# A change to a kernel

A Trainium2 kernel in raw Bass. Each change is traced through the code before it is run; then its result is given, and at the end why.

## The inputs

From the reference program:

~~~python
D_MODEL = 1024
BATCH = 1
SEQ = 256
DEPTH = 2
N_A_LAYERS = DEPTH // 2
N_B_LAYERS = DEPTH - N_A_LAYERS
HG_HEADS = 8
HG_DK = D_MODEL // HG_HEADS
HG_DV = D_MODEL // HG_HEADS
HG_CHUNK = 32
SW_Q_HEADS = 16
SW_KV_HEADS = 4
SW_HEAD_DIM = D_MODEL // SW_Q_HEADS
SW_GROUP = SW_Q_HEADS // SW_KV_HEADS
SW_WINDOW = 128
ROPE_THETA = 500000.0
ROPE_DIMS = SW_HEAD_DIM // 4
PEER_HEADS = 8
PEER_NKEYS = 128
PEER_EXPERTS = PEER_NKEYS * PEER_NKEYS
PEER_QDIM = 256
PEER_HALF = PEER_QDIM // 2
PEER_TOPK = 16
PEER_TOKEN_BLOCK = 128
DN_ALPHA = (2.0 * DEPTH) ** 0.25
DN_BETA = (8.0 * DEPTH) ** -0.25
LN_EPS = 1e-5
RMS_EPS = 1e-6
kernel_name = "yoco_hgrn2_swa_sink_peer_deepnorm"
F32 = jnp.float32
_drawn_inputs = setup_inputs
def setup_inputs(seed: int = 0) -> dict:
    key = jax.random.key(seed)
    ks = jax.random.split(key, 20)
    D = D_MODEL
    HGW = HG_HEADS * HG_DK
    nrm = jax.random.normal
    x = nrm(ks[0], (BATCH, SEQ, D), F32)
    positions = (jnp.arange(SEQ, dtype=jnp.int32)[None, :]
                 + jax.random.randint(ks[1], (BATCH, 1), 0, SEQ, dtype=jnp.int32))
    col_scale = jnp.concatenate([jnp.ones((2 * HGW,), F32), DN_BETA * jnp.ones((HGW,), F32),
                                 jnp.ones((HGW,), F32)]) * (D ** -0.5)
    hg_w_in = nrm(ks[2], (N_A_LAYERS, D, 4 * HGW), F32) * col_scale
    hg_lb = 0.1 * nrm(ks[3], (N_A_LAYERS + 1, HGW), F32)
    hg_norm_w = 1.0 + 0.02 * nrm(ks[4], (N_A_LAYERS, HG_HEADS * HG_DV), F32)
    hg_w_o = nrm(ks[5], (N_A_LAYERS, HG_HEADS * HG_DV, D), F32) * ((HG_HEADS * HG_DV) ** -0.5) * DN_BETA
    sw_w_q = nrm(ks[6], (N_B_LAYERS, D, SW_Q_HEADS * SW_HEAD_DIM), F32) * (D ** -0.5)
    sw_sinks = 0.5 * nrm(ks[7], (N_B_LAYERS, SW_Q_HEADS), F32)
    sw_w_o = nrm(ks[8], (N_B_LAYERS, SW_Q_HEADS * SW_HEAD_DIM, D), F32) * ((SW_Q_HEADS * SW_HEAD_DIM) ** -0.5) * DN_BETA
    kvw = SW_KV_HEADS * SW_HEAD_DIM
    w_kv = jnp.concatenate([nrm(ks[9], (D, kvw), F32) * (D ** -0.5),
                            nrm(ks[10], (D, kvw), F32) * (D ** -0.5) * DN_BETA], axis=1)
    peer_w_q = nrm(ks[11], (DEPTH, D, PEER_HEADS * PEER_QDIM), F32) * (D ** -0.5)
    peer_sub_keys = nrm(ks[12], (DEPTH, PEER_HEADS, 2, PEER_NKEYS, PEER_HALF), F32) * (PEER_HALF ** -0.5)
    peer_u = nrm(ks[13], (DEPTH, PEER_EXPERTS, D), F32) * (D ** -0.5)
    peer_v = nrm(ks[14], (DEPTH, PEER_EXPERTS, D), F32) * DN_BETA
    ln_mix_g = 1.0 + 0.02 * nrm(ks[15], (DEPTH, D), F32)
    ln_mix_b = 0.02 * nrm(ks[16], (DEPTH, D), F32)
    ln_ffn_g = 1.0 + 0.02 * nrm(ks[17], (DEPTH, D), F32)
    ln_ffn_b = 0.02 * nrm(ks[18], (DEPTH, D), F32)
    return {"x": x, "positions": positions, "hg_w_in": hg_w_in, "hg_lb": hg_lb,
            "hg_norm_w": hg_norm_w, "hg_w_o": hg_w_o, "sw_w_q": sw_w_q, "sw_sinks": sw_sinks,
            "sw_w_o": sw_w_o, "w_kv": w_kv, "peer_w_q": peer_w_q, "peer_sub_keys": peer_sub_keys,
            "peer_u": peer_u, "peer_v": peer_v, "ln_mix_g": ln_mix_g, "ln_mix_b": ln_mix_b,
            "ln_ffn_g": ln_ffn_g, "ln_ffn_b": ln_ffn_b}
def setup_inputs(seed=0):
    import zlib
    import numpy as np
    out = dict(_drawn_inputs(seed))
    spreads = {}
    factors = {'hg_lb': 2.963, 'sw_sinks': 29.238}
    for name, (base, spread) in spreads.items():
        noise = np.random.default_rng([zlib.crc32(name.encode()), seed]).standard_normal(out[name].shape)
        drawn = base * np.exp(spread * noise) if base else spread * noise
        out[name] = __import__('jax').numpy.asarray(drawn.astype(out[name].dtype))
    for name, factor in factors.items():
        out[name] = (out[name] * factor).astype(out[name].dtype)
    return out
~~~

## The kernel

This version passes the check below. Parts that the changes do not touch are left out, as marked.

~~~python
from contextlib import ExitStack
import numpy as np
import concourse.bass as bass
from concourse import mybir
F32 = mybir.dt.float32
F32R = mybir.dt.float32r
BF16 = mybir.dt.bfloat16
I32 = mybir.dt.int32
U32 = mybir.dt.uint32
ALU = mybir.AluOpType
ACT = mybir.ActivationFunctionType
AX = mybir.AxisListType.X
P = 128
D = 1024
SEQ = 256
TB = SEQ // P
DC = D // P
HEADS = 8
CHUNK = 32
NCH = SEQ // CHUNK
CPB = P // CHUNK
QH = 16
KVH = 4
GRP = QH // KVH
HD = D // QH
ROPE = HD // 4
HALF = ROPE // 2
THETA = 500000.0
TOPK = 16
NKEYS = 128
NHC = 2 * HEADS
DEPTH = 2
ALPHA = (2.0 * DEPTH) ** 0.25
LN_EPS = 1e-5
RMS_EPS = 1e-6
LOWEST = -3.0e38
TWO_PI = 6.283185307179586
# ... lines 38 to 40 left out
PI_IN = 3.1415925
ROUND = 12582912.0
UNIT = 1024
RAW = 4
RING = 4
AHEAD = 2
U_F = 0
U_Q = U_F + DC
U_I = U_Q + DC
U_G = U_I + DC
U_O0 = U_G + DC
U_PQ0 = U_O0 + DC
U_D0 = U_PQ0 + NHC
U_KV = U_D0 + 2 * NKEYS
U_WQ = U_KV + DC // 2
U_O1 = U_WQ + DC
U_PQ1 = U_O1 + DC
U_D1 = U_PQ1 + NHC
N_UNITS = U_D1 + 2 * NKEYS
U_PQ = (U_PQ0, U_PQ1)
U_D = (U_D0, U_D1)
TILES_LOOP = 4
TRIPS = (NKEYS - 4) // TILES_LOOP
OH = 8
QT = 512 // NKEYS
GATE_TRIPS = SEQ // (4 * QT)
STOP_UNITS = {1: U_PQ0 + 4, 2: U_KV + 4, 3: U_PQ1 + 4}
def head_at(j):
    return 2 * (j % 2) + j // 2
class Chain:
    def __init__(self, eng, sem):
        self.eng, self.sem, self.n, self.more = eng, sem, 0, 0
# ... lines 73 to 76 left out
    def enter(self, i, per_trip):
        self.start, self.per_trip, self.more = self.n, per_trip, i * per_trip
    def leave(self, trips):
        assert self.n - self.start == self.per_trip, (self.n - self.start, self.per_trip)
        self.n, self.more = self.start + self.per_trip * trips, 0
def build(nc, xT, positions, stream, keys, lb, norm_w, sinks, ln, out, stages=99):
    with ExitStack() as ctx:
        def sb(name, shape, dt=F32):
            return ctx.enter_context(nc.sbuf_tensor(name, shape, dt))
        def sem(name):
            return ctx.enter_context(nc.semaphore(name))
# ... lines 88 to 105 left out
        def overlaid(*groups):
            sizes = []
            keep = {}
            for g in groups:
                inner = ExitStack()
                for name, shape, dt in g:
                    keep[name] = inner.enter_context(nc.sbuf_tensor(name, shape, dt))
                sizes.append(sum(int(np.prod(s[1:])) * (2 if dt == BF16 else 4) for _, s, dt in g))
                inner.close()
            ctx.enter_context(nc.sbuf_tensor(f"room_{groups[0][0][0]}", [P, max(sizes) // 4], F32))
            return keep
# ... lines 117 to 128 left out
        onehot1, gelu_a = small["onehot1"], small["gelu_a"]
        w_full, w_hi, w_lo, ln_par = small["w_full"], small["w_hi"], small["w_lo"], small["ln_par"]
        big = overlaid(
            [("gates", [P, SEQ, NKEYS], F32)],
            [("fT", [P, HEADS, SEQ], F32), ("kT", [P, HEADS, SEQ], F32), ("decT", [P, HEADS, SEQ], F32),
             ("qT", [P, HEADS, SEQ], F32), ("klT", [P, HEADS, SEQ], F32), ("kl_row", [P, TB, D], F32),
             ("v_row", [P, TB, D], F32), ("g_row", [P, TB, D], F32), ("o_row", [P, TB, D], F32),
# ... lines 136 to 139 left out
             ("pos_i", [P, TB], I32), ("pos_f", [P, TB], F32), ("freq", [P, HALF], F32),
             ("ang", [P, TB, HALF], F32), ("rnd", [P, TB, HALF], F32), ("red", [P, TB, HALF], F32),
             ("ones_f", [P, P], F32)],
            [("h_row", [P, TB, D], F32), ("keys_t", [P, NHC, NKEYS], F32), ("q_t", [P, 2, SEQ], F32),
             ("sc", [P, 2, TB, NKEYS], F32), ("sc_cut", [P, TB, NKEYS], F32),
             ("idx_u", [P, TB, NHC, TOPK], U32),
             ("val", [P, TB, NHC, TOPK], F32), ("idx", [P, TB, NHC, TOPK], F32),
# ... lines 147 to 160 left out
        B = type("Big", (), big)
        h_row = B.h_row
        acc = ctx.enter_context(nc.psum_tensor("acc", [P, TB, D], F32))
        wk = ctx.enter_context(nc.psum_tensor("wk", [P, 4, 512], F32))
        raw_in = [sem(f"raw_in{i}") for i in range(RAW)]
        hi_ready, lo_ready, unit_done = sem("hi_ready"), sem("lo_ready"), sem("unit_done")
# ... lines 167 to 183 left out
        q_ready, sc_ready, sc_copied, sc_done = (
            sem("q_ready"), sem("sc_ready"), sem("sc_copied"), sem("sc_done"))
        gate_in, gate_exp, choice_ready, choice_turned, choice_read = (
            sem("gate_in"), sem("gate_exp"), sem("choice_ready"), sem("choice_turned"), sem("choice_read"))
        onehot1_ready, onehot2_ready = sem("onehot1_ready"), sem("onehot2_ready")
        weighted_pool, weighted_act = sem("weighted_pool"), sem("weighted_act")
        gate_mm, gate_read = sem("gate_mm"), sem("gate_read")
        act_ready, w_ready, tile_done = sem("act_ready"), sem("w_ready"), sem("tile_done")
        aq_read, akv_read, roped, a_turned, a_turn_read = (
            sem("aq_read"), sem("akv_read"), sem("roped"), sem("a_turned"), sem("a_turn_read"))
# ... lines 194 to 197 left out
        block = ctx.enter_context(nc.Block())
        def split_hi(act, c, i=0):
            if type(i) is int and c + RING * i >= N_UNITS:
                return
            act.wait_ge(raw_in[c % RAW], 16 * (c // RAW + 1) + 16 * i)
            if type(i) is not int or c >= RING:
                act.wait_ge(unit_done, c - RING + 1 + RING * i)
            act.activation(hi[:, c % RING, :], raw[:, c % RAW, :], ACT.Copy).then_inc(hi_ready, 1)
        def split_lo(eng, c, i=0):
            if type(i) is int and c + RING * i >= N_UNITS:
                return
            eng.wait_ge(hi_ready, c + 1 + RING * i)
            eng.tensor_tensor(lo[:, c % RING, :], raw[:, c % RAW, :], hi[:, c % RING, :].bitcast(F32),
                              ALU.subtract).then_inc(lo_ready, 1)
        @block.sync
        def _(sp):
# ... lines 214 to 216 left out
            with sp.Fori(1, n_units // RING) as i:
                for c in range(RING):
                    sp.wait_ge(lo_ready, c - RAW + 1 + RING * i)
                    sp.dma_start(raw[:, c % RAW, :], stream[bass.ds(c + RING * i, 1)].rearrange(
                        "o p f -> (o p) f")).then_inc(raw_in[c % RAW], 16)
            sp.wait_ge(row_ready, {1: 4, 2: 6, 3: 8}.get(stages, 10))
            sp.dma_start(out, h_row[:]).then_inc(stored, 16)
            sp.wait_ge(stored, 16)
        @block.gpsimd
        def _(pool):
# ... lines 227 to 249 left out
            def weigh_onehots(l):
                def step(c, i):
                    n = 4 * GATE_TRIPS * l + c
                    pool.wait_ge(onehot1_ready, 2 * GATE_TRIPS * l + c // 2 + 1 + 2 * i)
                    if n >= 4 or type(i) is not int:
                        pool.wait_ge(gate_mm, n - 3 + 4 * i)
                    gate = gateT[:, bass.ds(4 * QT * i + QT * c, QT)]
                    pool.tensor_tensor(
                        weighted[:, c],
                        onehot1[:, c // 2, :, c % 2 * QT:(c % 2 + 1) * QT].rearrange("p k t -> p t k"),
                        gate.unsqueeze(2).broadcast_to([P, QT, NKEYS]), ALU.mult).then_inc(
                        weighted_pool, 1)
                pool.wait_ge(choice_read, TB * (l + 1))
                for c in range(3):
                    step(c, 0)
                with pool.Fori(1, GATE_TRIPS) as i:
                    for c in range(3):
                        step(c, i)
            for k in range(min(2 * DEPTH, stages)):
                if k % 2 == 0:
                    pool.wait_ge(unit_done, (U_O0, U_O1)[k // 2] + 1)
                    pool.dma_start(B.keys_t[:], keys[k // 2]).then_inc(keys_in, 16)
                else:
                    pool.wait_ge(unit_done, U_D[k // 2] + 2 * NKEYS)
                for a in range(2):
                    pool.dma_start(ln_par[:, a, :], ln[k, a:a + 1, :].rearrange("a d -> (a d)")
                                   .partition_broadcast(P)).then_inc(par_in, 16)
                if k % 2 == 0 and stages > k + 1:
                    pool.wait_ge(lo_ready, U_PQ[k // 2] + AHEAD)
                    for u in range(U_PQ[k // 2], U_PQ[k // 2] + NHC):
                        split_lo(pool, u + AHEAD)
                    weigh_onehots(k // 2)
                if k == 1 and stages > 2:
                    own(pool.memset(B.bias_att[:], 0.0))
# ... lines 284 to 290 left out
        def _(pe):
            def col_unit(c, i, bank):
                pe.wait_ge(lo_ready, c + 1 + RING * i)
                s = c % RING
                for dc in range(DC):
                    wh, wl = hi[:, s, dc * P:(dc + 1) * P], lo[:, s, dc * P:(dc + 1) * P]
                    o = wk[:, bank, 0:SEQ]
                    pe.matmul(o, wh, hT_hi[:, dc, :], start=(dc == 0), stop=False)
                    pe.matmul(o, wh, hT_lo[:, dc, :], start=False, stop=False)
                    last = pe.matmul(o, wl, hT_hi[:, dc, :], start=False, stop=(dc == DC - 1))
                last.then_inc(unit_done, 1)
            def residual(tb):
                t = slice(tb * P, (tb + 1) * P)
                for dc in range(DC):
                    o = acc[:, tb, dc * P:(dc + 1) * P]
                    pe.matmul(o, hT_hi[:, dc, t], alpha_hi[:], start=(dc % 4 == 0), stop=False,
                              skip_group_check=True)
                    pe.matmul(o, hT_hi[:, dc, t], alpha_lo[:], start=False, stop=False,
                              skip_group_check=True)
                    pe.matmul(o, hT_lo[:, dc, t], alpha_hi[:], start=False, stop=False,
                              skip_group_check=True)
            def row_units(u, dsts, start=True):
                for k in range(4):
                    pe.wait_ge(lo_ready, u + k + 1)
                    s = (u + k) % RING
                    for j in range(2):
# ... lines 317 to 400 left out
            def scores(l, c, i):
                n = NHC * l + c
                pe.wait_ge(q_ready, n + 1 + 4 * i)
                if n >= 2 or type(i) is not int:
                    pe.wait_ge(sc_copied, n - 1 + 4 * i)
                key = B.keys_t[:, bass.ds(c + 4 * i, 1), :].rearrange("p o k -> p (o k)")
                for tb in range(TB):
                    t = slice(tb * P, (tb + 1) * P)
                    last = pe.matmul(wk[:, 2 + c % 2, t], B.q_t[:, c % 2, t], key, start=True, stop=True)
                last.then_inc(sc_ready, 1)
            def choice_step(l, c, i):
                n = NHC * l + c
                if n >= 2 or type(i) is not int:
                    pe.wait_ge(q_ready, n - 1 + 4 * i)
                col_unit(U_PQ[l] + c, i, c % 2)
                if c >= 1:
                    scores(l, c - 1, i)
            def peer(l):
# ... lines 419 to 422 left out
                with pe.Fori(1, 4) as i:
                    for c in range(4):
                        if c == 0:
                            pe.wait_ge(q_ready, NHC * l - 1 + 4 * i)
                            col_unit(U_PQ[l], i, 0)
                            scores(l, 3, i - 1)
                        else:
                            choice_step(l, c, i)
                scores(l, 3, 3)
                for tb in range(TB):
                    residual(tb)
                for tb in range(TB):
                    pe.wait_ge(choice_ready, TB * l + tb + 1)
                    if tb == 0:
                        pe.wait_ge(sc_copied, NHC * (l + 1))
                    for a, src in enumerate((B.gate[:, tb].rearrange("p h k -> p (h k)"),
                                             B.key_sel[:, tb, 0, :], B.key_sel[:, tb, 1, :])):
                        last = pe.transpose(wk[:, tb, a * P:(a + 1) * P], src, ident[:])
                    last.then_inc(choice_turned, 1)
                def gate_step(c, i):
                    n = 4 * GATE_TRIPS * l + c
                    pe.wait_ge(onehot2_ready, 2 * GATE_TRIPS * l + c // 2 + 1 + 2 * i)
                    if c < 3:
                        pe.wait_ge(weighted_pool, 3 * GATE_TRIPS * l + c + 1 + 3 * i)
                    else:
                        pe.wait_ge(weighted_act, GATE_TRIPS * l + 1 + i)
                    if n >= 4 or type(i) is not int:
                        pe.wait_ge(gate_read, n - 3 + 4 * i)
                    for b in range(QT):
                        last = pe.matmul(wk[:, c, b * P:(b + 1) * P], onehot2[:, c // 2, c % 2 * QT + b, :],
                                         weighted[:, c, b, :], start=True, stop=True)
                    last.then_inc(gate_mm, 1)
                pe.wait_ge(choice_read, TB * (l + 1))
                for c in range(4):
                    gate_step(c, 0)
                with pe.Fori(1, GATE_TRIPS) as i:
                    for c in range(4):
                        gate_step(c, i)
                def up(c, i, n):
                    if NKEYS * l + n >= 4:
                        pe.wait_ge(act_ready, NKEYS * l + n - 3)
                    col_unit(c, i, n % 4)
                def down(c, i, n, slot, final=False):
                    pe.wait_ge(lo_ready, c + 1 + RING * i)
                    pe.wait_ge(w_ready, NKEYS * l + n + 1)
                    s = c % RING
                    for tb in range(TB):
                        wh, wl = w_hi[:, slot, tb * P:(tb + 1) * P], w_lo[:, slot, tb * P:(tb + 1) * P]
                        for half in range(2):
                            f = slice(half * 512, (half + 1) * 512)
                            pe.matmul(acc[:, tb, f], wh, hi[:, s, f], start=False, stop=False,
                                      skip_group_check=True)
                            pe.matmul(acc[:, tb, f], wh, lo[:, s, f], start=False, stop=False,
                                      skip_group_check=True)
                            last = pe.matmul(acc[:, tb, f], wl, hi[:, s, f], start=False, stop=final,
                                             skip_group_check=True)
                    last.then_inc(unit_done, 1)
                u = U_D[l]
                pe.wait_ge(gate_read, 4 * GATE_TRIPS * (l + 1))
                up(u, 0, 0)
                up(u + 1, 0, 1)
                down(u + 2, 0, 0, 0)
                with pe.Fori(0, TRIPS) as i:
                    for b in range(TILES_LOOP):
                        n = 1 + b
                        c = u + 3 + 2 * b
                        pe.wait_ge(act_ready, max(NKEYS * l + n - 2, 1) + 4 * i)
                        col_unit(c, 2 * i, (n + 1) % 4)
                        down(c + 1, 2 * i, n + 4 * i, n % 2)
                n = NKEYS - 3
                c = u + 2 * n + 1
                for m in (n, n + 1):
                    up(c, 0, m + 1)
                    down(c + 1, 0, m, m % 2)
                    c += 2
                down(c, 0, NKEYS - 1, (NKEYS - 1) % 2, True)
            def attention():
# ... lines 500 to 578 left out
        def _(act):
# ... lines 580 to 590 left out
            def hgrn():
# ... lines 592 to 623 left out
                for g in range(4):
                    tb, half = divmod(g, 2)
                    act.wait_ge(kl_turned, g + 1)
                    act.activation(B.kl_row[:, tb, half * 512:(half + 1) * 512], wk[:, g, :],
                                   ACT.Copy).then_inc(kl_read, 1)
                for tb in range(TB):
                    act.wait_ge(o_sum, tb + 1)
                    act.activation(B.o_row[:, tb, :], acc[:, tb, :], ACT.Copy).then_inc(o_copied, 1)
                    act.wait_ge(o_sq, tb + 1)
                    act.activation(B.ssq[:, tb, :], B.ssq[:, tb, :], ACT.Sqrt).then_inc(o_rms, 1)
# ... lines 634 to 638 left out
            def peer(l):
                def q_step(c, i):
                    n = NHC * l + c
                    act.wait_ge(unit_done, U_PQ[l] + c + 1 + RING * i)
                    if n >= 2 or type(i) is not int:
                        act.wait_ge(sc_ready, n - 1 + 4 * i)
                    act.activation(B.q_t[:, c % 2, :], wk[:, c % 2, 0:SEQ], ACT.Copy).then_inc(
                        q_ready, 1)
                def s_step(c, i):
                    n = NHC * l + c
                    act.wait_ge(sc_ready, n + 1 + 4 * i)
                    if n >= 2 or type(i) is not int:
                        act.wait_ge(sc_done, n - 1 + 4 * i)
                    act.activation(B.sc[:, c % 2].rearrange("p b k -> p (b k)"),
                                   wk[:, 2 + c % 2, 0:SEQ], ACT.Copy).then_inc(sc_copied, 1)
                for c in range(4):
                    split_hi(act, U_PQ[l] + c + AHEAD)
# ... lines 656 to 658 left out
                with act.Fori(1, 4) as i:
                    for c in range(4):
                        split_hi(act, U_PQ[l] + c + AHEAD, i)
                        if c == 0:
                            act.wait_ge(unit_done, U_PQ[l] + 1 + RING * i)
                            act.wait_ge(sc_ready, NHC * l - 1 + 4 * i)
                            act.activation(B.q_t[:, 0, :], wk[:, 0, 0:SEQ], ACT.Copy).then_inc(
                                q_ready, 1)
                            s_step(3, i - 1)
                        else:
                            q_step(c, i)
                            s_step(c - 1, i)
                s_step(3, 3)
                for tb in range(TB):
                    act.wait_ge(gate_in, TB * l + tb + 1)
                    act.activation(B.gate[:, tb], B.gate[:, tb], ACT.Exp).then_inc(gate_exp, 1)
                for tb in range(TB):
# ... lines 676 to 678 left out
                    act.activation(key1T[:, t], wk[:, tb, P:2 * P], ACT.Copy)
                    act.activation(key2T[:, t], wk[:, tb, 2 * P:3 * P], ACT.Copy).then_inc(choice_read, 1)
                def gate_trip(i):
                    n = 4 * GATE_TRIPS * l
                    act.wait_ge(onehot1_ready, 2 * GATE_TRIPS * l + 2 + 2 * i)
                    if l > 0 or type(i) is not int:
                        act.wait_ge(gate_mm, n + 4 * i)
                    for b in range(QT):
                        last = act.activation(weighted[:, 3, b, :], onehot1[:, 1, :, QT + b], ACT.Copy,
                                              scale=gateT[:, bass.ds(4 * QT * i + 3 * QT + b, 1)])
                    last.then_inc(weighted_act, 1)
                    for c in range(4):
                        act.wait_ge(gate_mm, n + c + 1 + 4 * i)
                        act.activation(B.gates[:, bass.ds(4 * QT * i + QT * c, QT), :].rearrange(
                            "p t k -> p (t k)"), wk[:, c, :], ACT.Copy).then_inc(gate_read, 1)
                gate_trip(0)
                with act.Fori(1, GATE_TRIPS) as i:
                    gate_trip(i)
                def gelu(n, i, c, ci):
                    act.wait_ge(unit_done, c + 1 + RING * ci)
                    if NKEYS * l + n >= 2:
                        act.wait_ge(w_ready, NKEYS * l + n - 1 + 4 * i)
                    act.activation(gelu_a[:, n % 2, :], wk[:, n % 4, 0:SEQ], ACT.Gelu).then_inc(
                        act_ready, 1)
                u = U_D[l]
                split_hi(act, u + 2)
                gelu(0, 0, u, 0)
                split_hi(act, u + 3)
                split_hi(act, u + 4)
                with act.Fori(0, TRIPS) as i:
                    for b in range(TILES_LOOP):
                        n, c = 1 + b, u + 3 + 2 * b
                        if b == 0:
                            act.wait_ge(unit_done, u + 2 + 8 * i)
                            act.wait_ge(w_ready, NKEYS * l + 1 + 4 * i)
                            act.activation(gelu_a[:, 1, :], wk[:, 1, 0:SEQ], ACT.Gelu).then_inc(
                                act_ready, 1)
                        else:
                            gelu(n, i, c - 2, 2 * i)
                        split_hi(act, c + 2, 2 * i)
                        split_hi(act, c + 3, 2 * i)
                c = u + 2 * (NKEYS - 3) + 1
                for n in range(NKEYS - 3, NKEYS):
                    gelu(n, 0, c - 2, 0)
                    split_hi(act, c + 2)
# ... lines 724 to 727 left out
            def attention():
                for u in range(U_KV, U_KV + 4):
                    split_hi(act, u + AHEAD)
                act.wait_ge(unit_done, U_KV + 4)
                act.activation(B.kv_row[:].rearrange("p b s f -> p b (s f)"), wk[:, 0:2, :],
                               ACT.Copy).then_inc(akv_read, 1)
                for g in range(2):
                    for k in range(4):
                        split_hi(act, U_WQ + 4 * g + k + AHEAD)
                    act.wait_ge(unit_done, U_WQ + 4 * g + 4)
                    act.activation(B.q_row[:, :, g * 512:(g + 1) * 512],
                                   wk[:, 2 - 2 * g:4 - 2 * g, :], ACT.Copy).then_inc(aq_read, 1)
                for tb in range(TB):
                    for half in range(3):
                        g = 3 * tb + half
                        act.wait_ge(a_turned, g + 1)
                        dst = (B.aqT[:, 4 * half:4 * half + 4, tb * P:(tb + 1) * P] if half < 2
                               else B.k2T[:, :, tb * P:(tb + 1) * P])
                        act.activation(dst, wk[:, g % 4, :].rearrange("p (b t) -> p b t", b=4),
                                       ACT.Copy).then_inc(a_turn_read, 1)
                for n in range(TB * KVH):
                    tb, kv = divmod(n, KVH)
                    first = 0 if tb else P
                    act.wait_ge(shifted, n + 1)
                    if n >= 2:
                        act.wait_ge(p_turned, n - 1)
                    for j in range(GRP):
                        act.activation(B.prob[:, n % 2, j, first:], B.logit[:, n % 2, j, first:], ACT.Exp,
                                       bias=B.nmax[:, n % 2, j:j + 1],
                                       accum_out=B.rsum[:, n % 2, j:j + 1])
                    last = act.activation(B.sexp[:, n % 2, :], B.sexp[:, n % 2, :], ACT.Exp)
                    last.then_inc(probs, 1)
                turn_step(3)
                for u in range(U_O1, U_O1 + DC):
                    split_hi(act, u + AHEAD)
                norm_step(2)
                turn_step(4)
# ... lines 765 to 773 left out
        def _(dve):
# ... lines 775 to 784 left out
            def layer_norm(k, u_last):
                dve.wait_ge(unit_done, u_last + 1)
                for tb in range(TB):
                    dve.bn_stats(stats[:, tb, 0, :], acc[:, tb, 0:512])
                    own(dve.bn_stats(stats[:, tb, 1, :], acc[:, tb, 512:1024]))
                    own(dve.bn_aggr(mean_var[:, tb, :], stats[:, tb].rearrange("p a b -> p (a b)")))
                own(dve.tensor_scalar(rinv[:], mean_var[:, :, 1], LN_EPS, None, ALU.add))
                dve.reciprocal(rinv[:], rinv[:]).then_inc(var_ready, 1)
                dve.wait_ge(rstd_ready, k + 1)
                for tb in range(TB):
                    own(dve.tensor_scalar(h_row[:, tb, :], acc[:, tb, :], mean_var[:, tb, 0:1],
                                          rstd[:, tb:tb + 1], ALU.subtract, ALU.mult))
                    if tb == 0:
                        dve.wait_ge(par_in, 32 * (k + 1))
                    own(dve.tensor_tensor(h_row[:, tb, :], h_row[:, tb, :], ln_par[:, 0, :], ALU.mult))
                    dve.tensor_tensor(h_row[:, tb, :], h_row[:, tb, :], ln_par[:, 1, :],
                                      ALU.add).then_inc(row_ready, 1)
# ... lines 802 to 914 left out
            def peer(l):
# ... lines 916 to 936 left out
                for tb in range(TB):
# ... lines 938 to 959 left out
                    dve.tensor_tensor(B.gate[:, tb], B.top_s[:, tb],
                                      B.top_s[:, tb, :, 0:1].broadcast_to([P, HEADS, TOPK]),
                                      ALU.subtract).then_inc(gate_in, 1)
                    j = B.top_j[:, tb].rearrange("p h k -> p (h k)")
                    dve.tensor_scalar(B.j_int[:, 0, :], j, 4, None, ALU.logical_shift_right)
# ... lines 965 to 974 left out
                            B.pick[:].rearrange("p (h k) a -> p h k a", h=HEADS),
                            i4[:, :, c, :].unsqueeze(2).broadcast_to([P, HEADS, TOPK, TOPK]), ALU.mult))
                        own(dve.tensor_reduce(B.key_sel[:, tb, c, :], B.picked[:], AX, ALU.add))
                    dve.wait_ge(gate_exp, TB * l + tb + 1)
                    own(dve.tensor_reduce(B.gsum[:, tb, :], B.gate[:, tb], AX, ALU.add))
                    own(dve.reciprocal(B.gsum[:, tb, :], B.gsum[:, tb, :]))
                    dve.tensor_tensor(B.gate[:, tb], B.gate[:, tb],
                                      B.gsum[:, tb, :].unsqueeze(2).broadcast_to([P, HEADS, TOPK]),
                                      ALU.mult).then_inc(choice_ready, 1)
                dve.wait_ge(choice_read, TB * (l + 1))
                def onehot_step(c, i):
                    n = 4 * GATE_TRIPS * l + 2 * c
                    later = l > 0 or type(i) is not int
                    if later:
                        dve.wait_ge(weighted_pool, 3 * GATE_TRIPS * l - 1 + c + 3 * i)
                        if c == 1:
                            dve.wait_ge(weighted_act, GATE_TRIPS * l + i)
                    t = bass.ds(4 * QT * i + OH * c, OH)
                    dve.tensor_tensor(onehot1[:, c], iota_b[:],
                                      key1T[:, t].unsqueeze(1).broadcast_to([P, NKEYS, OH]),
                                      ALU.is_equal).then_inc(onehot1_ready, 1)
                    if later:
                        dve.wait_ge(gate_mm, n - 2 + 4 * i)
                    dve.tensor_tensor(onehot2[:, c], iota[:].unsqueeze(1).broadcast_to([P, OH, NKEYS]),
                                      key2T[:, t].unsqueeze(2).broadcast_to([P, OH, NKEYS]),
                                      ALU.is_equal).then_inc(onehot2_ready, 1)
                for c in range(2):
                    onehot_step(c, 0)
                with dve.Fori(1, GATE_TRIPS) as i:
                    for c in range(2):
                        onehot_step(c, i)
                def weigh(n, i):
                    dve.wait_ge(act_ready, NKEYS * l + n + 1 + 4 * i)
                    if n:
                        dve.wait_ge(w_ready, NKEYS * l + n + 4 * i)
                    at = bass.ds(n + 4 * i, 1)
                    g = B.gates[:, :, at].rearrange("p t o -> p (t o)")
                    dve.tensor_tensor(w_full[:], gelu_a[:, n % 2, :], g, ALU.mult)
                    own(dve.tensor_tensor(w_hi[:, n % 2, :], gelu_a[:, n % 2, :], g, ALU.mult))
                    dve.tensor_tensor(w_lo[:, n % 2, :], w_full[:], w_hi[:, n % 2, :].bitcast(F32),
                                      ALU.subtract).then_inc(w_ready, 1)
                u = U_D[l]
                dve.wait_ge(gate_read, 4 * GATE_TRIPS * (l + 1))
                dve.wait_ge(lo_ready, u + AHEAD)
                split_lo(dve, u + 2)
                weigh(0, 0)
                split_lo(dve, u + 3)
                split_lo(dve, u + 4)
                with dve.Fori(0, TRIPS) as i:
                    own.enter(i, TILES_LOOP)
                    for b in range(TILES_LOOP):
                        n, c = 1 + b, u + 3 + 2 * b
                        dve.wait_ge(unit_done, c - 2 + 8 * i)
                        weigh(n, i)
                        split_lo(dve, c + 2, 2 * i)
                        split_lo(dve, c + 3, 2 * i)
                    own.leave(TRIPS)
                c = u + 2 * (NKEYS - 3) + 1
                for n in range(NKEYS - 3, NKEYS):
                    dve.wait_ge(unit_done, c - 2)
                    weigh(n, 0)
                    split_lo(dve, c + 2)
                    if n < NKEYS - 1:
                        split_lo(dve, c + 3)
                    c += 2
                layer_norm(2 * l + 1, u + 2 * NKEYS - 1)
            def attention():
                for u in range(U_KV, U_KV + 4):
                    split_lo(dve, u + AHEAD)
# ... lines 1044 to 1126 left out
            if stages > 3:
                peer(1)
def col_blocks(w):
    return w.reshape(DC, P, -1, P).transpose(2, 1, 0, 3).reshape(-1, P, UNIT)
def row_blocks(w):
    return w.reshape(DC // 2, 2, P, -1, 512).transpose(3, 0, 2, 1, 4).reshape(-1, P, UNIT)
def peer_units(w_q, u_tab, v_tab):
    up = u_tab.reshape(NKEYS, P, DC, P).transpose(0, 3, 2, 1).reshape(NKEYS, P, UNIT)
    down = v_tab.reshape(NKEYS, P, D)
    dense = np.empty((2 * NKEYS, P, UNIT), up.dtype)
    dense[0] = up[0]
    dense[1:-1:2] = up[1:]
    dense[2::2] = down[:-1]
    dense[-1] = down[-1]
    return [col_blocks(w_q), dense]
def kernel(x, positions, hg_w_in, hg_lb, hg_norm_w, hg_w_o, sw_w_q, sw_sinks, sw_w_o, w_kv, peer_w_q,
           peer_sub_keys, peer_u, peer_v, ln_mix_g, ln_mix_b, ln_ffn_g, ln_ffn_b):
    import concourse.bacc as bacc
    from concourse.bass_utils import run_bass_kernel_spmd
    w_in = hg_w_in[0]
    stream = np.concatenate(
        [col_blocks(w_in[:, D:2 * D]), col_blocks(w_in[:, 0:D]), row_blocks(w_in[:, 2 * D:]),
         row_blocks(hg_w_o[0])]
        + peer_units(peer_w_q[0], peer_u[0], peer_v[0])
        + [row_blocks(w_kv), row_blocks(sw_w_q[0]), row_blocks(sw_w_o[0])]
        + peer_units(peer_w_q[1], peer_u[1], peer_v[1]))
    assert stream.shape == (N_UNITS, P, UNIT)
    arrays = {
        "xT": x.reshape(SEQ, DC, P).transpose(2, 1, 0).reshape(P, DC * SEQ),
        "positions": positions.reshape(TB, P).transpose(1, 0),
        "stream": stream,
        "keys": peer_sub_keys.reshape(DEPTH, NHC, NKEYS, P).transpose(0, 3, 1, 2),
        "lb": hg_lb.reshape(2, HEADS, P).transpose(2, 0, 1),
        "norm_w": hg_norm_w.reshape(D),
        "sinks": sw_sinks.reshape(QH),
        "ln": np.stack([np.stack([g[l], b[l]]) for l in range(DEPTH)
                        for g, b in ((ln_mix_g, ln_mix_b), (ln_ffn_g, ln_ffn_b))]),
    }
    nc = bacc.Bacc("TRN2", target_bir_lowering=False, num_devices=1)
    arrays = {f"{k}_dram": np.ascontiguousarray(a) for k, a in arrays.items()}
    args = [nc.dram_tensor(k, a.shape, mybir.dt.from_np(a.dtype), kind="ExternalInput").ap()
            for k, a in arrays.items()]
    out = nc.dram_tensor("out_dram", (P, TB, D), F32, kind="ExternalOutput").ap()
    build(nc, *args, out)
    r = run_bass_kernel_spmd(nc, [arrays], core_ids=[0])
    return np.asarray(r.results[0]["out_dram"]).transpose(1, 0, 2).reshape(1, SEQ, D)
~~~

## The check

Each version is built for the chip and then run in the instruction-level simulator with its race detector on. The run must end, and the outputs must be finite and agree with the reference within bounds. A version can fail by a data race, a semaphore race, a deadlock, NaN or inf, wrong values, a read of memory that it has not written, or a refusal by the build. The simulator fills memory that was never written with NaN and refuses most reads of bytes that still belong to an earlier tile. The race detector takes semaphore waits and drains, with what follows from them, as order. Queue order serves between TensorE's matmuls and transposes, except in the row-tile case below; on another engine it does not order a compute instruction's write after an earlier compute instruction's read, whatever the distance. It also counts as data races, when nothing orders them, two engines on one PSUM bank and 32-partition quadrant, reads included; two matmuls from different row tiles of one tiling mode into one bank and quadrant; and two Pool instructions in which different Q7 cores both read or both write the same 16 partitions, the cores being counted from each operand's start partition. A wait on an engine's compute instruction covers its earlier compute instructions. Most reads of SBUF or PSUM bytes last written under another tensor's name are refused, padding included.

## Change 1, to the kernel above

~~~diff
--- before.py
+++ after.py
@@ -50,17 +50,22 @@
 U_G = U_I + DC
 U_O0 = U_G + DC
 U_PQ0 = U_O0 + DC
-U_D0 = U_PQ0 + NHC
-U_KV = U_D0 + 2 * NKEYS
+U_EARLY0 = U_PQ0 + NHC
+U_KV = U_EARLY0 + 2 * NKEYS
 U_WQ = U_KV + DC // 2
 U_O1 = U_WQ + DC
 U_PQ1 = U_O1 + DC
-U_D1 = U_PQ1 + NHC
-N_UNITS = U_D1 + 2 * NKEYS
+U_EARLY1 = U_PQ1 + NHC
+N_UNITS = U_EARLY1 + 2 * NKEYS
+EARLY = 24
+EARLY_EXP = 4
+TILES_LOOP = 4
+TRIPS = (NKEYS - EARLY - 4) // TILES_LOOP
 U_PQ = (U_PQ0, U_PQ1)
-U_D = (U_D0, U_D1)
-TILES_LOOP = 4
-TRIPS = (NKEYS - 4) // TILES_LOOP
+U_EARLY = (U_EARLY0, U_EARLY1)
+U_DOWN = tuple(u + EARLY for u in U_EARLY)
+U_REST = tuple(u + 2 * EARLY for u in U_EARLY)
+U_END = tuple(u + 2 * NKEYS for u in U_EARLY)
 OH = 8
 QT = 512 // NKEYS
 GATE_TRIPS = SEQ // (4 * QT)
@@ -129,7 +134,7 @@
         onehot1, gelu_a = small["onehot1"], small["gelu_a"]
         w_full, w_hi, w_lo, ln_par = small["w_full"], small["w_hi"], small["w_lo"], small["ln_par"]
         big = overlaid(
-            [("gates", [P, SEQ, NKEYS], F32)],
+            [("gates", [P, NKEYS, SEQ], F32)],
             [("fT", [P, HEADS, SEQ], F32), ("kT", [P, HEADS, SEQ], F32), ("decT", [P, HEADS, SEQ], F32),
              ("qT", [P, HEADS, SEQ], F32), ("klT", [P, HEADS, SEQ], F32), ("kl_row", [P, TB, D], F32),
              ("v_row", [P, TB, D], F32), ("g_row", [P, TB, D], F32), ("o_row", [P, TB, D], F32),
@@ -140,7 +145,8 @@
              ("pos_i", [P, TB], I32), ("pos_f", [P, TB], F32), ("freq", [P, HALF], F32),
              ("ang", [P, TB, HALF], F32), ("rnd", [P, TB, HALF], F32), ("red", [P, TB, HALF], F32),
              ("ones_f", [P, P], F32)],
-            [("h_row", [P, TB, D], F32), ("keys_t", [P, NHC, NKEYS], F32), ("q_t", [P, 2, SEQ], F32),
+            [("h_row", [P, TB, D], F32), ("act_room", [P, EARLY * SEQ - TB * D], F32),
+             ("keys_t", [P, NHC, NKEYS], F32), ("q_t", [P, 2, SEQ], F32),
              ("sc", [P, 2, TB, NKEYS], F32), ("sc_cut", [P, TB, NKEYS], F32),
              ("idx_u", [P, TB, NHC, TOPK], U32),
              ("val", [P, TB, NHC, TOPK], F32), ("idx", [P, TB, NHC, TOPK], F32),
@@ -187,7 +193,8 @@
             sem("gate_in"), sem("gate_exp"), sem("choice_ready"), sem("choice_turned"), sem("choice_read"))
         onehot1_ready, onehot2_ready = sem("onehot1_ready"), sem("onehot2_ready")
         weighted_pool, weighted_act = sem("weighted_pool"), sem("weighted_act")
-        gate_mm, gate_read = sem("gate_mm"), sem("gate_read")
+        gate_mm, gate_read, early_weighed = sem("gate_mm"), sem("gate_read"), sem("early_weighed")
+        w_hi_ready = sem("w_hi_ready")
         act_ready, w_ready, tile_done = sem("act_ready"), sem("w_ready"), sem("tile_done")
         aq_read, akv_read, roped, a_turned, a_turn_read = (
             sem("aq_read"), sem("akv_read"), sem("roped"), sem("a_turned"), sem("a_turn_read"))
@@ -270,14 +277,15 @@
                     pool.wait_ge(unit_done, (U_O0, U_O1)[k // 2] + 1)
                     pool.dma_start(B.keys_t[:], keys[k // 2]).then_inc(keys_in, 16)
                 else:
-                    pool.wait_ge(unit_done, U_D[k // 2] + 2 * NKEYS)
+                    pool.wait_ge(unit_done, U_END[k // 2])
                 for a in range(2):
                     pool.dma_start(ln_par[:, a, :], ln[k, a:a + 1, :].rearrange("a d -> (a d)")
                                    .partition_broadcast(P)).then_inc(par_in, 16)
                 if k % 2 == 0 and stages > k + 1:
                     pool.wait_ge(lo_ready, U_PQ[k // 2] + AHEAD)
-                    for u in range(U_PQ[k // 2], U_PQ[k // 2] + NHC):
-                        split_lo(pool, u + AHEAD)
+                    with pool.Fori(0, (NHC + EARLY) // RING) as i:
+                        for c in range(RING):
+                            split_lo(pool, U_PQ[k // 2] + AHEAD + c, i)
                     weigh_onehots(k // 2)
                 if k == 1 and stages > 2:
                     own(pool.memset(B.bias_att[:], 0.0))
@@ -431,10 +439,17 @@
                 scores(l, 3, 3)
                 for tb in range(TB):
                     residual(tb)
+                pe.wait_ge(q_ready, NHC * (l + 1))
+                pe.wait_ge(sc_copied, NHC * (l + 1))
+                for c in range(4):
+                    col_unit(U_EARLY[l] + c, 0, c)
+                with pe.Fori(1, EARLY // 4) as i:
+                    for c in range(4):
+                        pe.wait_ge(act_ready, NKEYS * l + c - 3 + 4 * i)
+                        col_unit(U_EARLY[l] + c, i, c)
+                pe.wait_ge(act_ready, NKEYS * l + EARLY)
                 for tb in range(TB):
                     pe.wait_ge(choice_ready, TB * l + tb + 1)
-                    if tb == 0:
-                        pe.wait_ge(sc_copied, NHC * (l + 1))
                     for a, src in enumerate((B.gate[:, tb].rearrange("p h k -> p (h k)"),
                                              B.key_sel[:, tb, 0, :], B.key_sel[:, tb, 1, :])):
                         last = pe.transpose(wk[:, tb, a * P:(a + 1) * P], src, ident[:])
@@ -448,6 +463,7 @@
                         pe.wait_ge(weighted_act, GATE_TRIPS * l + 1 + i)
                     if n >= 4 or type(i) is not int:
                         pe.wait_ge(gate_read, n - 3 + 4 * i)
+                        pe.wait_ge(early_weighed, 2 * GATE_TRIPS * l + c // 2 - 1 + 2 * i)
                     for b in range(QT):
                         last = pe.matmul(wk[:, c, b * P:(b + 1) * P], onehot2[:, c // 2, c % 2 * QT + b, :],
                                          weighted[:, c, b, :], start=True, stop=True)
@@ -458,10 +474,6 @@
                 with pe.Fori(1, GATE_TRIPS) as i:
                     for c in range(4):
                         gate_step(c, i)
-                def up(c, i, n):
-                    if NKEYS * l + n >= 4:
-                        pe.wait_ge(act_ready, NKEYS * l + n - 3)
-                    col_unit(c, i, n % 4)
                 def down(c, i, n, slot, final=False):
                     pe.wait_ge(lo_ready, c + 1 + RING * i)
                     pe.wait_ge(w_ready, NKEYS * l + n + 1)
@@ -477,23 +489,27 @@
                             last = pe.matmul(acc[:, tb, f], wl, hi[:, s, f], start=False, stop=final,
                                              skip_group_check=True)
                     last.then_inc(unit_done, 1)
-                u = U_D[l]
+                with pe.Fori(0, EARLY // 4) as i:
+                    for c in range(4):
+                        down(U_DOWN[l] + c, i, c + 4 * i, c % 2)
+                u = U_REST[l]
                 pe.wait_ge(gate_read, 4 * GATE_TRIPS * (l + 1))
-                up(u, 0, 0)
-                up(u + 1, 0, 1)
-                down(u + 2, 0, 0, 0)
+                pe.wait_ge(early_weighed, 2 * GATE_TRIPS * (l + 1))
+                col_unit(u, 0, EARLY % 4)
+                col_unit(u + 1, 0, (EARLY + 1) % 4)
+                down(u + 2, 0, EARLY, 0)
                 with pe.Fori(0, TRIPS) as i:
                     for b in range(TILES_LOOP):
-                        n = 1 + b
+                        n = EARLY + 1 + b
                         c = u + 3 + 2 * b
-                        pe.wait_ge(act_ready, max(NKEYS * l + n - 2, 1) + 4 * i)
+                        pe.wait_ge(act_ready, NKEYS * l + n - 2 + 4 * i)
                         col_unit(c, 2 * i, (n + 1) % 4)
                         down(c + 1, 2 * i, n + 4 * i, n % 2)
-                n = NKEYS - 3
-                c = u + 2 * n + 1
-                for m in (n, n + 1):
-                    up(c, 0, m + 1)
-                    down(c + 1, 0, m, m % 2)
+                c = U_END[l] - 5
+                for n in (NKEYS - 3, NKEYS - 2):
+                    pe.wait_ge(act_ready, NKEYS * l + n - 2)
+                    col_unit(c, 0, (n + 1) % 4)
+                    down(c + 1, 0, n, n % 2)
                     c += 2
                 down(c, 0, NKEYS - 1, (NKEYS - 1) % 2, True)
             def attention():
@@ -669,7 +685,13 @@
                             q_step(c, i)
                             s_step(c - 1, i)
                 s_step(3, 3)
-                for tb in range(TB):
+                for tb, (first, last) in enumerate(((0, EARLY_EXP), (EARLY_EXP, EARLY // 4))):
+                    with act.Fori(first, last) as i:
+                        for c in range(4):
+                            split_hi(act, U_EARLY[l] + c + AHEAD, i)
+                            act.wait_ge(unit_done, U_EARLY[l] + c + 1 + RING * i)
+                            act.activation(B.gates[:, bass.ds(4 * i + c, 1), :].rearrange(
+                                "p o t -> p (o t)"), wk[:, c, 0:SEQ], ACT.Gelu).then_inc(act_ready, 1)
                     act.wait_ge(gate_in, TB * l + tb + 1)
                     act.activation(B.gate[:, tb], B.gate[:, tb], ACT.Exp).then_inc(gate_exp, 1)
                 for tb in range(TB):
@@ -689,35 +711,37 @@
                     last.then_inc(weighted_act, 1)
                     for c in range(4):
                         act.wait_ge(gate_mm, n + c + 1 + 4 * i)
-                        act.activation(B.gates[:, bass.ds(4 * QT * i + QT * c, QT), :].rearrange(
-                            "p t k -> p (t k)"), wk[:, c, :], ACT.Copy).then_inc(gate_read, 1)
+                        act.activation(
+                            B.gates[:, EARLY:, bass.ds(4 * QT * i + QT * c, QT)],
+                            wk[:, c, :].rearrange("p (t k) -> p k t", t=QT)[:, EARLY:, :],
+                            ACT.Copy).then_inc(gate_read, 1)
                 gate_trip(0)
                 with act.Fori(1, GATE_TRIPS) as i:
                     gate_trip(i)
                 def gelu(n, i, c, ci):
                     act.wait_ge(unit_done, c + 1 + RING * ci)
-                    if NKEYS * l + n >= 2:
-                        act.wait_ge(w_ready, NKEYS * l + n - 1 + 4 * i)
+                    act.wait_ge(w_ready, NKEYS * l + n - 1 + 4 * i)
                     act.activation(gelu_a[:, n % 2, :], wk[:, n % 4, 0:SEQ], ACT.Gelu).then_inc(
                         act_ready, 1)
-                u = U_D[l]
+                act.wait_ge(early_weighed, 2 * GATE_TRIPS * (l + 1))
+                with act.Fori(0, EARLY // 4) as i:
+                    for c in range(4):
+                        act.wait_ge(unit_done, U_DOWN[l] + c - 1 + RING * i)
+                        act.activation(w_hi[:, c % 2, :], B.gates[:, bass.ds(4 * i + c, 1), :].rearrange(
+                            "p o t -> p (o t)"), ACT.Copy).then_inc(w_hi_ready, 1)
+                        split_hi(act, U_DOWN[l] + c + AHEAD, i)
+                u = U_REST[l]
                 split_hi(act, u + 2)
-                gelu(0, 0, u, 0)
+                gelu(EARLY, 0, u, 0)
                 split_hi(act, u + 3)
                 split_hi(act, u + 4)
                 with act.Fori(0, TRIPS) as i:
                     for b in range(TILES_LOOP):
-                        n, c = 1 + b, u + 3 + 2 * b
-                        if b == 0:
-                            act.wait_ge(unit_done, u + 2 + 8 * i)
-                            act.wait_ge(w_ready, NKEYS * l + 1 + 4 * i)
-                            act.activation(gelu_a[:, 1, :], wk[:, 1, 0:SEQ], ACT.Gelu).then_inc(
-                                act_ready, 1)
-                        else:
-                            gelu(n, i, c - 2, 2 * i)
+                        n, c = EARLY + 1 + b, u + 3 + 2 * b
+                        gelu(n, i, c - 2, 2 * i)
                         split_hi(act, c + 2, 2 * i)
                         split_hi(act, c + 3, 2 * i)
-                c = u + 2 * (NKEYS - 3) + 1
+                c = U_END[l] - 5
                 for n in range(NKEYS - 3, NKEYS):
                     gelu(n, 0, c - 2, 0)
                     split_hi(act, c + 2)
@@ -975,6 +999,7 @@
                             B.pick[:].rearrange("p (h k) a -> p h k a", h=HEADS),
                             i4[:, :, c, :].unsqueeze(2).broadcast_to([P, HEADS, TOPK, TOPK]), ALU.mult))
                         own(dve.tensor_reduce(B.key_sel[:, tb, c, :], B.picked[:], AX, ALU.add))
+                for tb in range(TB):
                     dve.wait_ge(gate_exp, TB * l + tb + 1)
                     own(dve.tensor_reduce(B.gsum[:, tb, :], B.gate[:, tb], AX, ALU.add))
                     own(dve.reciprocal(B.gsum[:, tb, :], B.gsum[:, tb, :]))
@@ -982,6 +1007,13 @@
                                       B.gsum[:, tb, :].unsqueeze(2).broadcast_to([P, HEADS, TOPK]),
                                       ALU.mult).then_inc(choice_ready, 1)
                 dve.wait_ge(choice_read, TB * (l + 1))
+                def weigh_early(c, i):
+                    dve.wait_ge(gate_read, 4 * GATE_TRIPS * l + 2 * c + 2 + 4 * i)
+                    t = bass.ds(4 * QT * i + 2 * QT * c, 2 * QT)
+                    acts = B.gates[:, 0:EARLY, t]
+                    dve.tensor_tensor(
+                        acts, acts, wk[:, 2 * c:2 * c + 2, :].rearrange("p b (t k) -> p k (b t)", t=QT)[
+                            :, 0:EARLY, :], ALU.mult).then_inc(early_weighed, 1)
                 def onehot_step(c, i):
                     n = 4 * GATE_TRIPS * l + 2 * c
                     later = l > 0 or type(i) is not int
@@ -998,38 +1030,48 @@
                     dve.tensor_tensor(onehot2[:, c], iota[:].unsqueeze(1).broadcast_to([P, OH, NKEYS]),
                                       key2T[:, t].unsqueeze(2).broadcast_to([P, OH, NKEYS]),
                                       ALU.is_equal).then_inc(onehot2_ready, 1)
+                    if type(i) is not int:
+                        weigh_early(c, i - 1)
                 for c in range(2):
                     onehot_step(c, 0)
                 with dve.Fori(1, GATE_TRIPS) as i:
                     for c in range(2):
                         onehot_step(c, i)
+                for c in range(2):
+                    weigh_early(c, GATE_TRIPS - 1)
                 def weigh(n, i):
                     dve.wait_ge(act_ready, NKEYS * l + n + 1 + 4 * i)
-                    if n:
-                        dve.wait_ge(w_ready, NKEYS * l + n + 4 * i)
+                    dve.wait_ge(w_ready, NKEYS * l + n + 4 * i)
                     at = bass.ds(n + 4 * i, 1)
-                    g = B.gates[:, :, at].rearrange("p t o -> p (t o)")
+                    g = B.gates[:, at, :].rearrange("p o t -> p (o t)")
                     dve.tensor_tensor(w_full[:], gelu_a[:, n % 2, :], g, ALU.mult)
                     own(dve.tensor_tensor(w_hi[:, n % 2, :], gelu_a[:, n % 2, :], g, ALU.mult))
                     dve.tensor_tensor(w_lo[:, n % 2, :], w_full[:], w_hi[:, n % 2, :].bitcast(F32),
                                       ALU.subtract).then_inc(w_ready, 1)
-                u = U_D[l]
-                dve.wait_ge(gate_read, 4 * GATE_TRIPS * (l + 1))
-                dve.wait_ge(lo_ready, u + AHEAD)
+                dve.wait_ge(lo_ready, U_DOWN[l] + AHEAD)
+                with dve.Fori(0, EARLY // 4) as i:
+                    for c in range(4):
+                        dve.wait_ge(w_hi_ready, EARLY * l + c + 1 + 4 * i)
+                        dve.tensor_tensor(w_lo[:, c % 2, :], B.gates[:, bass.ds(4 * i + c, 1), :].rearrange(
+                            "p o t -> p (o t)"), w_hi[:, c % 2, :].bitcast(F32), ALU.subtract).then_inc(
+                            w_ready, 1)
+                        split_lo(dve, U_DOWN[l] + c + AHEAD, i)
+                u = U_REST[l]
                 split_lo(dve, u + 2)
-                weigh(0, 0)
+                dve.wait_ge(unit_done, U_DOWN[l] + EARLY - 1)
+                weigh(EARLY, 0)
                 split_lo(dve, u + 3)
                 split_lo(dve, u + 4)
                 with dve.Fori(0, TRIPS) as i:
                     own.enter(i, TILES_LOOP)
                     for b in range(TILES_LOOP):
-                        n, c = 1 + b, u + 3 + 2 * b
+                        n, c = EARLY + 1 + b, u + 3 + 2 * b
                         dve.wait_ge(unit_done, c - 2 + 8 * i)
                         weigh(n, i)
                         split_lo(dve, c + 2, 2 * i)
                         split_lo(dve, c + 3, 2 * i)
                     own.leave(TRIPS)
-                c = u + 2 * (NKEYS - 3) + 1
+                c = U_END[l] - 5
                 for n in range(NKEYS - 3, NKEYS):
                     dve.wait_ge(unit_done, c - 2)
                     weigh(n, 0)
@@ -1037,7 +1079,7 @@
                     if n < NKEYS - 1:
                         split_lo(dve, c + 3)
                     c += 2
-                layer_norm(2 * l + 1, u + 2 * NKEYS - 1)
+                layer_norm(2 * l + 1, U_END[l] - 1)
             def attention():
                 for u in range(U_KV, U_KV + 4):
                     split_lo(dve, u + AHEAD)
@@ -1133,12 +1175,12 @@
 def peer_units(w_q, u_tab, v_tab):
     up = u_tab.reshape(NKEYS, P, DC, P).transpose(0, 3, 2, 1).reshape(NKEYS, P, UNIT)
     down = v_tab.reshape(NKEYS, P, D)
-    dense = np.empty((2 * NKEYS, P, UNIT), up.dtype)
-    dense[0] = up[0]
-    dense[1:-1:2] = up[1:]
-    dense[2::2] = down[:-1]
-    dense[-1] = down[-1]
-    return [col_blocks(w_q), dense]
+    rest = np.empty((2 * (NKEYS - EARLY), P, UNIT), up.dtype)
+    rest[0] = up[EARLY]
+    rest[1:-1:2] = up[EARLY + 1:]
+    rest[2::2] = down[EARLY:-1]
+    rest[-1] = down[-1]
+    return [col_blocks(w_q), up[:EARLY], down[:EARLY], rest]
 def kernel(x, positions, hg_w_in, hg_lb, hg_norm_w, hg_w_o, sw_w_q, sw_sinks, sw_w_o, w_kv, peer_w_q,
            peer_sub_keys, peer_u, peer_v, ln_mix_g, ln_mix_b, ln_ffn_g, ln_ffn_b):
     import concourse.bacc as bacc
~~~

### Trace

1. Hunks in order.
- Constants: `U_D` is replaced by `U_EARLY`, `U_DOWN` (+24), `U_REST` (+48), `U_END` (+256). `TRIPS` = (128-24-4)/4 = 25.
- `gates` becomes [P, NKEYS, SEQ]. `act_room` (4096 floats) is put after `h_row`, so `keys_t` and its followers move up 16 KiB.
- New semaphores `early_weighed` and `w_hi_ready`.
- Pool: the `split_lo` loop covers 40 units; the parameter wait uses `U_END`.
- PE: 24 early up units before the transposes, an added `early_weighed` wait in `gate_step`, early downs, `up` removed.
- ACT: early Gelu into `gates`, strided gate copies, `w_hi` copies, simplified `gelu`.
- DVE: a split choice loop, `weigh_early`, early `w_lo`, shifted `weigh`.
- Host: `peer_units` reordered.

2. Unit numbering. `U_PQ0` = 40, `U_EARLY0` = 56, `U_DOWN` = 80, `U_REST` = 104, `U_END` = 312 = `U_KV`. All are multiples of 4, so the ring slot `c % 4` is stable. The rest has 208 units: `rest[0]` = up 24, then up(n) at 2(n-24)-1 and down(n) at 2(n-24)+2, with down 127 at 207.
PE loop, b=0, i=0: n=25, c=u+3 = up 26 and c+1=u+4 = down 25. Both agree. The last trip, i=24, b=3, has n=124. The tail `U_END[l] - 5` = u+203 = up 126, then u+204 = down 125, and finally u+207 = down 127. The numbering closes.

3. Are all units split once, in order? ACT's unchanged choice loop ends at `U_PQ`+17 = `U_EARLY`+1. The early loop does `U_EARLY`+2..+25 = `U_DOWN`+1. The copy loop does `U_DOWN`+2..+25 = `U_REST`+1. Then come u+2, u+3, u+4, and the trips from u+5 to u+204.
Pool does `U_PQ`+2..`U_PQ`+41 = `U_DOWN`+1. DVE, after `dve.wait_ge(lo_ready, U_DOWN[l] + AHEAD)`, does `U_DOWN`+2..`U_REST`+1 and goes on likewise. That wait also separates the two incrementers of `lo_ready`, so no mixed increments can meet a wait. Reuse of a `lo` slot follows `hi_ready`, which follows ACT's `unit_done` wait for the unit four earlier.

4. Early Gelu and the overlay. `B.gates[:, bass.ds(4 * i + c, 1), :]` for tiles 0..23 covers 24×256×4 = 24576 bytes. `h_row` is 8192 bytes and `act_room` is 16384, so the write ends where `keys_t` begins. Choice data still in use is not touched.
Is `h_row` still being read? Its turn precedes the `hT` operands of the up units on PE, and ACT waits `unit_done, U_EARLY[l] + c + 1 + RING * i`. A wait on PE covers its earlier reads, and the DVE writes of `h_row` come before those.

5. Moved `keys_t`. In layer 0 it now lies at 24–32 KiB of the room. In the HGRN group the four 8 KiB tensors fT, kT, decT, qT place `qT` there. The DMA waits for the first `U_O0` unit, which follows the HGRN matmuls on PE. The layout of the left-out attention tensors and their turns is not visible; nothing printed shows a live reader at that point.

6. Early PSUM banks. The first four `col_unit`s follow `q_ready` and `sc_copied` at 16(l+1), so banks 0–3 have been read by ACT. For i=1, c=0 the wait is `act_ready` ≥ 128l+1, tile 0 of the same bank. At i=5, c=3 it is 20, tile 19. Before the transposes `act_ready` ≥ 128l+24 frees all banks, which covers the moved `sc_copied` wait.

7. Could the early phase deadlock? ACT does 16 tiles, waits `gate_in` for block 0, does 8 more, then waits for block 1. DVE formerly waited `gate_exp` between blocks. Now both `gate_in` increments come before any `gate_exp` wait, so DVE reaches the second without ACT's second stretch. Pool's splits wait for ACT's `hi_ready`. The transposes come after the Gelus, and DVE's `choice_ready` needs only the exps. There is no cycle.
Does removing the wait between blocks expose DVE scratch? The last printed operation per block is `own(dve.tensor_reduce(...))`, a wait on DVE itself that covers its earlier accesses.

8. Gate trips. PE writes bank c; ACT copies k = 24..127 out and increments `gate_read`; DVE multiplies k = 0..23 from banks 2c and 2c+1. Can ACT and DVE meet in one bank? `weigh_early(c, i)` waits 64l+2c+2+4i: for c=0, i=0 that is 2, after ACT's banks 0 and 1. For c=1 it is 4.
Can PE overwrite early? At i=1, c=0 PE waits `early_weighed` ≥ 32l+1, c=2 ≥ 32l+2. At i=15, c=3 it is 32l+30, the second product of trip 14. Each is exactly the previous occupant. At l=1, i=0 the values 31 and 32 are already reached.

9. Order on DVE: `onehot_step(0,1)`, `weigh_early(0,0)`, `onehot_step(1,1)`, `weigh_early(1,0)`. The first needs `weighted_pool` 2 and `gate_mm` 2, both from trip 0. `weigh_early(0,0)` needs `gate_read` 2, also trip 0. ACT's trip 1 waits `onehot1_ready` 4, which trip 0 alone permits. PE trip 1 then needs `early_weighed` 1. Trip 2 repeats this: `gate_mm` 6 needs only `early_weighed` 1. The tail runs both halves of trip 15. Progress holds.

10. Operands of `weigh_early`. `"p b (t k) -> p k (b t)"`: b steps 512 and t steps 128 with count 4, so they merge to 8 steps of 128. Input one is SBUF [P,24,8] and the other is the only PSUM tensor input, as the Trainium skill's PSUM page requires. Reading several PSUM banks in one instruction is allowed there in its errata page. Source and destination in `gates` are identical elementwise. The Gelu values precede via `gate_read`, from the same engine, ACT.

11. ACT's strided copy writes `gates[:, EARLY:, t]` from the first trip, so it hits every byte above 24 KiB at once, unlike before. Are gate, key_sel and the choice data dead? PE's transposes precede ACT's reads for `choice_read`; DVE's last use precedes `choice_ready`. They are ordered. The copies fill 104×256 in all, and never touch the early rows DVE updates.

12. Early `w_hi`. ACT waits `early_weighed` 32(l+1), then for tile n `unit_done` ≥ `U_DOWN`+n-1, so tile n-2 (same slot) is finished. DVE's read for n-2 preceded that down through `w_ready`. DVE waits `w_hi_ready` 24l+n+1, which also carries the order over its own `gates` products, and increments `w_ready`. PE's down waits 128l+n+1.
At the handover `weigh(24)` waits `unit_done` ≥ `U_DOWN`+23: tile 22 is done, slot 0 free. `weigh(25)` waits u+1, so tile 23 is done. If `small` overlays `onehot1` with `w_hi`, pool and ACT reads are finished through `gate_mm`.

13. Main phase. `gelu(24)` waits `unit_done` u+1 and `w_ready` 23; `gelu(25)` waits u+2 and `w_ready` 24. At i=1, b=0, tile 29 is u+9 and the wait is u+10. The removed special case is exactly this formula. PE bank for up 26 is 2, `act_ready` ≥ 23; for up 28, bank 0, `act_ready` ≥ 25 = tile 24 read. Counts per layer: 24+104 = 128 for both `act_ready` and `w_ready`. `own.enter` still sees four per trip.

14. Values. `gates[k, t]` pairs first key k with the tile number and key 2 with the partition, matching `up` and `down`. gelu×gate is split into high and low as before. `layer_norm` overwrites `h_row` after `w_hi_ready` and `unit_done`, so ACT's reads are past.

15. Weighing. No fault was met. The riskiest new access is DVE's PSUM read in `weigh_early`, which shares banks with ACT and PE; it is closed by `gate_read ... 2 * c + 2 + 4 * i` and the `early_weighed` wait in `gate_step`. Doubt remains over the left-out attention layout against the moved `keys_t` and the unseen total of the third group. The forecast is that the version passes.

Verdict before the run: it passes the check (chance of passing: 85 in 100).

### Result

The version passed the check.

## Why change 1 passed

A near version failed with a data race:

~~~text
PsumBankConflict: PSUM bank conflict (core 0): DVE READ(wk) and the earlier Activation READ(wk) both use PSUM bank 4, partitions 0-31, and nothing orders them: the earlier instruction is Activation instruction #194 and engine DVE is only synchronized with Activation instructions through #189.
Prior Instruction I-4484 : ACT Activation wait:S[gate_mm]>=1 out=[dt.float32@gates_set+6144:[[32768, 128], [256, 104], [1, 4]]] in=[dt.float32@wk_set+24:[[2048, 128], [1, 104], [128, 4]], 0, 1, 0] func=ActivationFunctionType.Copy  update:S[gate_read]++1
[cut]
~~~

From that version to this one:

~~~diff
--- before.py
+++ after.py
@@ -1009,4 +1009,5 @@
                 dve.wait_ge(choice_read, TB * (l + 1))
                 def weigh_early(c, i):
+                    dve.wait_ge(gate_read, 4 * GATE_TRIPS * l + 2 * c + 2 + 4 * i)
                     t = bass.ds(4 * QT * i + 2 * QT * c, 2 * QT)
                     acts = B.gates[:, 0:EARLY, t]
@@ -1027,9 +1028,9 @@
                     if later:
                         dve.wait_ge(gate_mm, n - 2 + 4 * i)
-                    if type(i) is not int:
-                        weigh_early(c, i - 1)
                     dve.tensor_tensor(onehot2[:, c], iota[:].unsqueeze(1).broadcast_to([P, OH, NKEYS]),
                                       key2T[:, t].unsqueeze(2).broadcast_to([P, OH, NKEYS]),
                                       ALU.is_equal).then_inc(onehot2_ready, 1)
+                    if type(i) is not int:
+                        weigh_early(c, i - 1)
                 for c in range(2):
                     onehot_step(c, 0)
@@ -1038,5 +1039,4 @@
                         onehot_step(c, i)
                 for c in range(2):
-                    dve.wait_ge(gate_mm, 4 * GATE_TRIPS * (l + 1) - 2 + 2 * c)
                     weigh_early(c, GATE_TRIPS - 1)
                 def weigh(n, i):
~~~

The easiest place to break is the new PSUM read in `weigh_early`. DVE multiplies rows 0 to 23 straight out of `wk[:, 2 * c:2 * c + 2, :]`, while ACT copies rows 24 to 127 out of the same two banks. The columns are disjoint, but the checker counts two engines on one bank and quadrant as a race, reads included. The line that keeps them apart is `dve.wait_ge(gate_read, 4 * GATE_TRIPS * l + 2 * c + 2 + 4 * i)`: for l=0, c=0, i=0 it needs 2, so ACT's copies of both banks are complete.

The near version lacks that line. It has `gate_mm` waits, in `onehot_step` and before the last `weigh_early` calls; these prove that PE wrote the banks, not that ACT finished reading. Its message names this: the ACT copy with `wait:S[gate_mm]>=1`, input [1, 104] by [128, 4], updating `gate_read`, against a DVE read of `wk`, with DVE synchronized only through ACT #189 while the copy is #194. The copy is that of the first gate block; the DVE read is likely `weigh_early(0, 0)`. Moving `weigh_early` after `onehot2` does not supply this order; the wait does.

The trace in hindsight. The forecast was right. Step 8 decided it: it asked whether ACT and DVE meet in one bank and closed that with the `gate_read` values 2 and 4, which recount correctly; the near version's race is that same pair. PE's overwrite values 32l+1, 32l+2 and 32l+30 also recount.

Step 11 is false in "so it hits every byte above 24 KiB at once": each copy writes only four tokens in each of the 104 rows, so it reaches across that range without filling it. The order the step goes on to check is still needed and holds.

Step 13 is false in "The removed special case is exactly this formula": the `unit_done` wait agrees, but the removed lines waited for `w_ready` at `NKEYS * l + 1 + 4 * i`, one more than the `n - 1 + 4 * i` of `gelu` gives for n = 1. The weaker wait suffices, since the `gelu_a` slot was last used by tile n-2.

Steps 5 and 12 rested partly on left-out lines: the attention layout against the moved `keys_t`, and the `small` overlay. The pass settles both for the checker, as well as the unseen space total.

To carry over. When a second engine starts to read a PSUM bank that another engine also reads, check for a wait on that reader's completion, not only on the matmul that filled the bank: disjoint columns do not separate them, in the checker or on trn2.
